# A change to a kernel

A Trainium2 kernel in Tile. Each change is traced through the code before it is run; then its result is given, and at the end why.

## The inputs

From the reference program:

~~~python
D_MODEL = 1024
BATCH = 1
SEQ = 128
DEPTH = 2
DEC_BATCH = 1
DEC_SEQ = 512
PAST_LEN = 128
GRID_W = 64
N_EVEN = (DEPTH + 1) // 2
N_ODD = DEPTH // 2
N_DIR = 2
CONV_W = D_MODEL
CONV_TAPS = 3
WKV_W = D_MODEL
WKV_HEAD_DIM = 64
WKV_HEADS = WKV_W // WKV_HEAD_DIM
DECAY_RANK = 64
ICLR_RANK = 64
GN_EPS = 64e-5
GLA_HEADS = 4
GLA_DK_TOTAL = D_MODEL // 2
GLA_DV_TOTAL = D_MODEL
GLA_DK = GLA_DK_TOTAL // GLA_HEADS
GLA_DV = GLA_DV_TOTAL // GLA_HEADS
GLA_GATE_RANK = 16
GLA_GATE_NORM = 16.0
GLA_CHUNK = 64
EVEN_IN = 4 * CONV_W + 4 * WKV_W
ODD_IN = 2 * GLA_DK_TOTAL + 2 * GLA_DV_TOTAL
EVEN_SPLITS = [CONV_W, 2 * CONV_W, 3 * CONV_W, 4 * CONV_W, 4 * CONV_W + WKV_W, 4 * CONV_W + 2 * WKV_W, 4 * CONV_W + 3 * WKV_W]
ODD_SPLITS = [GLA_DK_TOTAL, 2 * GLA_DK_TOTAL, 2 * GLA_DK_TOTAL + GLA_DV_TOTAL]
NORM_EPS = 1e-6
kernel_name = 'bidir_conv_rwkv7_gla_diffusion_step'
~~~

The reference program's inputs, by name, type and shape:

~~~text
x_prompt: float32 [1, 128, 1024]
x_sample: float32 [1, 512, 1024]
state_wkv: float32 [1, 1, 2, 16, 64, 64]
state_gla: float32 [1, 1, 2, 4, 128, 256]
c: float32 [1, 1024]
c_ctx: float32 [1024]
norm_g: float32 [2, 1024]
ada_w: float32 [2, 1024, 3072]
ada_b: float32 [2, 3072]
final_g: float32 [1024]
e_w_in: float32 [1, 1024, 8192]
e_w_out: float32 [1, 2048, 1024]
conv_w: float32 [1, 3, 1024]
wkv_w0: float32 [1, 2, 1024]
wkv_w1: float32 [1, 2, 1024, 64]
wkv_w2: float32 [1, 2, 64, 1024]
wkv_a0: float32 [1, 2, 1024]
wkv_a1: float32 [1, 2, 1024, 64]
wkv_a2: float32 [1, 2, 64, 1024]
wkv_k_k: float32 [1, 1024]
wkv_k_a: float32 [1, 1024]
wkv_r_k: float32 [1, 16, 64]
wkv_ln_w: float32 [1, 1024]
wkv_ln_b: float32 [1, 1024]
o_w_in: float32 [1, 1024, 3072]
o_w_out: float32 [1, 1024, 1024]
gla_gk1: float32 [1, 2, 1024, 16]
gla_gk2: float32 [1, 2, 16, 512]
gla_gk_b: float32 [1, 2, 512]
gla_g_norm: float32 [1, 256]
~~~

## The kernel

This version passes the check below.

~~~python
import math
from contextlib import ExitStack
import concourse.bass as bass
import concourse.tile as tile
from concourse import mybir
from concourse._compat import with_exitstack
F32 = mybir.dt.float32
F32R = mybir.dt.float32r
AF = mybir.ActivationFunctionType
ALU = mybir.AluOpType
AX = mybir.AxisListType
PSUM = bass.MemoryType.PSUM
P = 128
D = 1024
KT = 8
TOK = 640
HT = 320
NCH = 20
C = 32
CW = math.exp(-0.5)
PCOLS = {}
_off = 0
for _n, _w in (("cc", 16), ("ng", 16), ("adab", 48), ("convw", 24), ("w0", 16), ("a0", 16),
               ("kk", 8), ("ka", 8), ("rk", 8), ("lnw", 8), ("lnb", 8), ("gkb", 8)):
    PCOLS[_n] = _off
    _off += _w
NPC = _off
CCOLS = {}
_off = 0
for _n, _w in (("id", 128), ("E", 32), ("mk", 128), ("sm", 322), ("hs", 2), ("bo", 128)
               ):
    CCOLS[_n] = _off
    _off += _w
NCC = _off
@with_exitstack
def tile_trunk(ctx, tc, A, O):
    nc = tc.nc
    V, S, G, T = nc.vector, nc.scalar, nc.gpsimd, nc.tensor
    def mm(*a, **kw):
        tc.keep_in_program_order(T.matmul(*a, **kw))
    def tr(*a, **kw):
        tc.keep_in_program_order(T.transpose(*a, **kw))
    CH, EV, SPL, PRE, FIN = 0, 1000, 2000, 3000, 4000
    def prio(x):
        tc.cur_priority = int(x)
    cst = ctx.enter_context(tc.tile_pool(name="cst", bufs=1))
    psM = ctx.enter_context(tc.tile_pool(name="psM", bufs=2, space=PSUM))
    psE = ctx.enter_context(ExitStack())
    psD = psE.enter_context(tc.tile_pool(name="psD", bufs=3, space=PSUM))
    psC = psE.enter_context(tc.tile_pool(name="psC", bufs=1, space=PSUM))
    def pd(name):
        return psD.tile([P, 512], F32, tag="d", name=name)
    def pm(name):
        return psM.tile([P, 512], F32, tag="m", name=name)
    drp = ctx.enter_context(tc.tile_pool(name="drp", bufs=1, space=bass.MemoryType.DRAM))
    oT = drp.tile([2 * D, TOK], F32, name="oT")
    con = cst.tile([P, NCC], F32, name="con")
    nc.sync.dma_start(con, A["consts"])
    prm = cst.tile([P, NPC], F32, name="prm")
    nc.sync.dma_start(prm, A["params"])
    def cc(n, w, o=0):
        return con[:, CCOLS[n] + o:CCOLS[n] + o + w]
    def pc(n, i, w=1):
        return prm[:, PCOLS[n] + i:PCOLS[n] + i + w]
    ident = cc("id", 128)
    der = cst.tile([P, 104], F32, name="der")
    V.tensor_scalar(der[:, 0:32], pc("w0", 0, 32), 0.5, None, op0=ALU.mult)
    V.tensor_scalar(der[:, 32:40], pc("ka", 0, 8), 0.5, None, op0=ALU.mult)
    V.tensor_scalar(der[:, 40:48], pc("ka", 0, 8), -0.5, 1.0, op0=ALU.mult, op1=ALU.add)
    V.tensor_scalar(der[:, 48:72], pc("rk", 0, 24), 0.5, None, op0=ALU.mult)
    V.tensor_scalar(der[:, 72:96], pc("convw", 0, 24), 0.5, None, op0=ALU.mult)
    cf = cst.tile([P, 16], F32, name="cf")
    cth = cst.tile([P, 16], F32, name="cth")
    S.activation(cth, pc("cc", 0, 16), AF.Tanh, scale=0.5)
    V.tensor_scalar(cth, cth, 0.5, 0.5, op0=ALU.mult, op1=ALU.add)
    V.tensor_tensor(cf, cth, pc("cc", 0, 16), op=ALU.mult)
    mhalf = cst.tile([P, 64], F32, name="mhalf")
    G.memset(mhalf, -0.5)
    mod = [cst.tile([P, 24, 2], F32, name=f"mod{l}") for l in range(2)]
    mul = [cst.tile([P, 8, 2], F32, name=f"mul{l}") for l in range(2)]
    e0 = ctx.enter_context(ExitStack())
    wp = e0.enter_context(tc.tile_pool(name="wp", bufs=1))
    hp_ = e0.enter_context(tc.tile_pool(name="hpool", bufs=1))
    def wraw(name):
        return wp.tile([P, 2, P], F32, tag="wraw", bufs=4, name=name)
    def ada(l, n):
        ps = pm(f"pada{l}_{n}")
        for q in range(4):
            w = wraw(f"wada{l}_{n}_{q}")
            nc.sync.dma_start(w, A["ada"][l, n, :, 2 * q:2 * q + 2])
            for k in range(2):
                kk = 2 * q + k
                T.matmul(ps[:, 0:2], w[:, k], cf[:, 2 * kk:2 * kk + 2], start=kk == 0, stop=kk == 7)
        V.tensor_tensor(mod[l][:, n], ps[:, 0:2], pc("adab", l * 24 + n).to_broadcast([P, 2]), op=ALU.add)
        if 8 <= n < 16:
            V.tensor_scalar(mul[l][:, n - 8], mod[l][:, n], 1.0, pc("ng", l * 8 + n - 8), op0=ALU.add, op1=ALU.mult)
    hh = hp_.tile([P, KT, TOK], F32R, name="hh")
    hl = hp_.tile([P, KT, TOK], F32R, name="hl")
    ex = e0.enter_context(ExitStack())
    xp = ex.enter_context(tc.tile_pool(name="xp", bufs=1))
    xt = xp.tile([P, 5, D], F32, name="xt")
    nc.scalar.dma_start(xt[:, 0], A["x_prompt"][0])
    nc.scalar.dma_start(xt[:, 1:5], A["x_sample"][0].rearrange("(t p) d -> p t d", p=P))
    ss = xp.tile([P, 5], F32, name="ss")
    rs = xp.tile([P, 5], F32, name="rs")
    for t in range(5):
        sq = xp.tile([P, D], F32, tag="sq", bufs=2, name=f"sq{t}")
        S.activation(sq, xt[:, t], AF.Square, accum_out=ss[:, t:t + 1])
    V.tensor_scalar(ss, ss, 1.0 / D, 1e-6, op0=ALU.mult, op1=ALU.add)
    G.tensor_tensor(rs, ss, mhalf[:, 0:5], op=ALU.pow)
    for t in range(5):
        V.tensor_scalar(xt[:, t], xt[:, t], rs[:, t:t + 1], None, op0=ALU.mult)
    for n in range(16):
        ada(0, n)
    for k in range(KT):
        pt = pd(f"pxT{k}")
        pt2 = pm(f"pxTp{k}")
        for t in range(5):
            o = pt[:, 128 * (t - 1):128 * t] if t else pt2[:, 0:128]
            T.transpose(o, xt[:, t, k * P:(k + 1) * P], ident)
        hf = xp.tile([P, TOK], F32, tag="hf", bufs=2, name=f"hf{k}")
        for (a, b, j) in ((0, 128, 0), (128, 640, 1)):
            src = pt[:, 0:512] if j else pt2[:, 0:128]
            V.tensor_scalar(hf[:, a:b], src, mul[0][:, k, j:j + 1], mod[0][:, k, j:j + 1], op0=ALU.mult, op1=ALU.add)
        S.activation(hh[:, k], hf, AF.Copy)
        V.tensor_tensor(hl[:, k], hf, hh[:, k].bitcast(F32), op=ALU.subtract)
    ex.close()
    def split_w(pool, w, bufs, name):
        hi = pool.tile(list(w.shape), F32R, tag="whi", bufs=bufs, name="wh_" + name)
        lo = pool.tile(list(w.shape), F32R, tag="wlo", bufs=bufs, name="wl_" + name)
        S.activation(hi, w, AF.Copy)
        G.tensor_tensor(lo, w, hi.bitcast(F32), op=ALU.subtract)
        return lo, hi
    def dense(src, name, evac):
        ws = []
        pr = tc.cur_priority
        prio(SPL)
        for q in range(4):
            w = wraw(f"wr_{name}_{q}")
            nc.sync.dma_start(w, src[:, 2 * q:2 * q + 2])
            ws.append(split_w(wp, w, 6, f"{name}_{q}"))
        prio(pr)
        for s in range(2):
            ps = pd(f"pd_{name}_{s}")
            t = slice(s * HT, (s + 1) * HT)
            for kk in range(KT):
                lo, hi = ws[kk // 2][0][:, kk % 2], ws[kk // 2][1][:, kk % 2]
                mm(ps[:, 0:HT], hi, hh[:, kk, t], start=kk == 0, stop=False)
                yield 134
                mm(ps[:, 0:HT], hi, hl[:, kk, t], start=False, stop=False)
                yield 134
                mm(ps[:, 0:HT], lo, hh[:, kk, t], start=False, stop=kk == KT - 1)
                if kk == KT - 1:
                    prio(EV)
                    evac(ps[:, 0:HT], t)
                    prio(pr)
                yield 134
    def run(g):
        for _ in g:
            pass
    def evac_act(dst, func=AF.Copy, **kw):
        return lambda ps, t: S.activation(dst[:, t], ps, func, **kw)
    def v2(t):
        return t.rearrange("p (s x) -> p s x", s=2)
    L0 = e0
    el = L0.enter_context(tc.tile_pool(name="el", bufs=1))
    wk = L0.enter_context(tc.tile_pool(name="wk", bufs=1))
    def et(tag, name, bufs=1):
        return el.tile([P, TOK], F32, tag=tag, bufs=bufs, name=name)
    hr1 = wk.tile([P, TOK], F32, name="hr1")
    ha1 = wk.tile([P, TOK], F32, name="ha1")
    run(dense(A["w1"], "w1", evac_act(hr1, AF.Tanh)))
    run(dense(A["a1"], "a1", evac_act(ha1)))
    Ai = wk.tile([P, C, C], F32, name="Ai")
    At = wk.tile([P, 240], F32, name="At")
    gst = wk.tile([P, 40], F32, name="gst")
    def lanes_of(s):
        r = [(0, 0, 4 + s), (1, 1, 19 - s)]
        if s < 4:
            r.append((2, 0, s))
        elif s >= 12:
            r.append((2, 1, 15 - s))
        return r
    adaq = [(0, n) for n in range(16, 24)] + [(1, n) for n in range(24)]
    def ada_next():
        ada(*adaq.pop(0))
    def conv_tile(j):
        b = {}
        def u():
            y0 = b["y"] = et("cy", f"cy{j}")
            yield from dense(A["ew"][j], f"u{j}", evac_act(y0))
        def gc():
            y0, cv = b["y"], et("cv", f"cv{j}")
            b["c"] = cv
            yield from dense(A["ew"][16 + j], f"gc{j}", lambda ps, t: V.tensor_tensor(y0[:, t], ps, y0[:, t], op=ALU.mult))
            w = [der[:, 72 + t * 8 + j:72 + t * 8 + j + 1] for t in range(3)]
            G.tensor_scalar(cv, y0, w[1], None, op0=ALU.mult)
            yr = y0.rearrange("p (r x) -> p r x", x=64)
            cr = cv.rearrange("p (r x) -> p r x", x=64)
            V.scalar_tensor_tensor(cr[:, :, 1:], yr[:, :, :-1], w[0], cr[:, :, 1:], op0=ALU.mult, op1=ALU.add)
            V.scalar_tensor_tensor(cr[:, :, :-1], yr[:, :, 1:], w[2], cr[:, :, :-1], op0=ALU.mult, op1=ALU.add)
            V.scalar_tensor_tensor(cv[:, 64:65], y0[:, 63:64], w[0], cv[:, 64:65], op0=ALU.mult, op1=ALU.add)
            V.scalar_tensor_tensor(cv[:, 63:64], y0[:, 64:65], w[2], cv[:, 63:64], op0=ALU.mult, op1=ALU.add)
        def gb():
            cv = b["c"]
            yield from dense(A["ew"][8 + j], f"gb{j}", lambda ps, t: V.tensor_tensor(cv[:, t], ps, cv[:, t], op=ALU.mult))
        def zc():
            y0, cv = b["y"], b["c"]
            def zev(ps, t):
                S.activation(y0[:, t], ps, AF.Tanh, scale=0.5)
                V.scalar_tensor_tensor(cv[:, t], y0[:, t], 1.0, cv[:, t], op0=ALU.add, op1=ALU.mult)
                V.tensor_tensor(cv[:, t], ps, cv[:, t], op=ALU.mult)
            yield from dense(A["ew"][24 + j], f"zc{j}", zev)
            G.dma_start(oT[j * P:(j + 1) * P], cv)
        return [u, gc, gb, zc]
    st = {}
    def p_k(hp):
        k = et("k", f"k{hp}")
        st[hp] = dict(k=k)
        yield from dense(A["ew"][40 + hp], f"k{hp}", evac_act(k))
    def p_r(hp):
        r = et("r", f"r{hp}")
        st[hp]["r"] = r
        yield from dense(A["ew"][32 + hp], f"r{hp}", evac_act(r))
    def p_v(hp):
        v = et("v", f"v{hp}", 2)
        st[hp]["v"] = v
        yield from dense(A["ew"][48 + hp], f"v{hp}", evac_act(v))
    def p_lr(hp):
        w2 = wp.tile([P, 2, P], F32, tag="w2", bufs=1, name=f"w2_{hp}")
        nc.sync.dma_start(w2[:, 0], A["w2"][:, hp * P:(hp + 1) * P])
        nc.sync.dma_start(w2[:, 1], A["a2"][:, hp * P:(hp + 1) * P])
        lw, ta = [], []
        for d in range(2):
            for (lst, i, src, boff, tg) in ((lw, 0, hr1, 0, "lw"), (ta, 1, ha1, 16, "ta")):
                o = et(f"{tg}{d}", f"{tg}{hp}_{d}")
                b = der[:, boff + d * 8 + hp:boff + d * 8 + hp + 1]
                for s in range(2):
                    ps = pm(f"plr{hp}_{d}_{tg}_{s}")
                    t = slice(s * HT, (s + 1) * HT)
                    mm(ps[:, 0:HT], w2[64 * d:64 * d + 64, i], src[64 * d:64 * d + 64, t], start=True, stop=True)
                    S.activation(o[:, t], ps[:, 0:HT], AF.Tanh, scale=0.5, bias=b)
                    yield 270
                lst.append(o)
        for d in range(2):
            G.tensor_scalar(lw[d], lw[d], -0.5 * CW, -0.5 * CW, op0=ALU.mult, op1=ALU.add)
            for t in (slice(0, HT), slice(HT, TOK)):
                m, x = cc("sm", HT, d), lw[d][:, t]
                if d == 1:
                    m, x = m[:, ::-1], x[:, ::-1]
                V.tensor_tensor_scan(x, m, x, 0.0, op0=ALU.mult, op1=ALU.add)
        st[hp].update(lw=lw, ta=ta)
    def p_kk(hp):
        k = st[hp]["k"]
        kk = et("kk", f"kk{hp}")
        st[hp]["kk"] = kk
        S.activation(kk, k, AF.Square, scale=pc("kk", hp))
        pss = pm(f"pss{hp}")
        for t in range(5):
            mm(pss[:, 2 * t:2 * t + 2], kk[:, t * P:(t + 1) * P], cc("hs", 2), start=True, stop=True)
        rn = el.tile([P, 10], F32, tag="rn", name=f"rn{hp}")
        V.tensor_scalar(rn, pss[:, 0:10], 1e-24, None, op0=ALU.max)
        G.tensor_tensor(rn, rn, mhalf[:, 0:10], op=ALU.pow)
        rnb = et("gn", f"rnb{hp}")
        V.tensor_copy(rnb.rearrange("p (a x) -> p a x", x=64), rn.unsqueeze(2).to_broadcast([P, 10, 64]))
        st[hp]["rnb"] = rnb
        yield 1000
    def p_kb(hp):
        k, kk, rnb = (st[hp][i] for i in ("k", "kk", "rnb"))
        for (t0, t1) in ((0, 3), (3, 5)):
            prb = pm(f"prb{hp}_{t0}")
            for t in range(t0, t1):
                tr(prb[:, (t - t0) * P:(t - t0 + 1) * P], rnb[:, t * P:(t + 1) * P], ident)
            u = slice(t0 * P, t1 * P)
            V.scalar_tensor_tensor(kk[:, u], k[:, u], pc("kk", hp), prb[:, 0:(t1 - t0) * P], op0=ALU.mult, op1=ALU.mult)
            yield 300
        q = st[hp]
        q["PC"] = wk.tile([P, 16, 3], F32, tag="PC", bufs=2, name=f"PC{hp}")
        q["ar"] = wk.tile([P, 2, NCH, 2, C], F32, tag="ar", bufs=2, name=f"ar{hp}")
        q["bk"] = wk.tile([P, 2, NCH, 2, C], F32, tag="bk", bufs=2, name=f"bk{hp}")
        q["G"] = wk.tile([P, 2, NCH, 2, C], F32, tag="G", bufs=2, name=f"G{hp}")
        q["W"] = wk.tile([P, 16, 3, 64], F32, tag="W", bufs=2, name=f"W{hp}")
    def v3(t, c0, c1):
        return t[:, c0 * C:c1 * C].rearrange("p (c x) -> p c x", x=C)
    def expand(hp, d, c0, c1):
        q = st[hp]
        r, k, kk, lw, ta = q["r"], q["k"], q["kk"], q["lw"][d], q["ta"][d]
        n, nt = c1 - c0, (c1 - c0) * C
        u = slice(c0 * C, c1 * C)
        nm = f"{hp}_{d}_{c0}"
        Pq = el.tile([P, 10 * C], F32, tag="Pq", bufs=1, name="Pq" + nm)
        iP = el.tile([P, 10 * C], F32, tag="iP", bufs=1, name="iP" + nm)
        S.activation(Pq, lw[:, u], AF.Exp)
        S.activation(iP, lw[:, u], AF.Exp, scale=-1.0)
        P3, kk3, r3 = v3(Pq, 0, n), v3(kk, c0, c1), v3(r, c0, c1)
        iP3, ta3, b13 = v3(iP, 0, n), v3(ta, c0, c1), v3(Pq, 0, n)
        PC, ar, bk = q["PC"], q["ar"][:, d, c0:c1], q["bk"][:, d, c0:c1]
        if d == 0:
            V.tensor_tensor(ar[:, :, 0, 1:], kk3[:, :, 1:], P3[:, :, :-1], op=ALU.mult)
            V.tensor_copy(ar[:, :, 0, 0:1], kk3[:, :, 0:1])
            end = P3[:, :, 31]
            if c0 == 0:
                V.tensor_copy(PC[:, 0:4, 2], end[:, 0:4])
                V.tensor_copy(PC[:, 0:6, 0], end[:, 4:10])
            else:
                V.tensor_copy(PC[:, 6:16, 0], end)
        else:
            V.tensor_tensor(ar[:, :, 0, :-1], kk3[:, :, :-1], P3[:, :, 1:], op=ALU.mult)
            V.tensor_copy(ar[:, :, 0, 31:32], kk3[:, :, 31:32])
            end = P3[:, :, 0]
            if c0 == 0:
                V.tensor_copy(PC[:, 12:16, 2], end[:, 0:4][:, ::-1])
                V.tensor_copy(PC[:, 10:16, 1], end[:, 4:10][:, ::-1])
            else:
                V.tensor_copy(PC[:, 0:10, 1], end[:, ::-1])
        V.tensor_tensor(ar[:, :, 1], r3, P3, op=ALU.mult)
        V.scalar_tensor_tensor(Pq, ta[:, u], 1.0, kk[:, u], op0=ALU.add, op1=ALU.mult)
        G.tensor_scalar(ta[:, u], ta[:, u], der[:, 32 + hp:33 + hp], der[:, 40 + hp:41 + hp], op0=ALU.mult, op1=ALU.add)
        V.scalar_tensor_tensor(bk[:, :, 0], b13, 0.5, iP3, op0=ALU.mult, op1=ALU.mult)
        V.tensor_tensor(ta[:, u], ta[:, u], k[:, u], op=ALU.mult)
        V.tensor_tensor(bk[:, :, 1], ta3, iP3, op=ALU.mult)
        for a0 in range(0, n, 5):
            ps = pm(f"pG{nm}_{a0}")
            for i in range(5):
                for h in range(2):
                    R = slice(64 * h, 64 * h + 64)
                    mm(ps[R, 64 * i:64 * i + 64], bk[R, a0 + i].rearrange("p a x -> p (a x)"),
                             ar[R, a0 + i].rearrange("p a x -> p (a x)"), start=True, stop=True)
            dst = q["G"][:, d, c0 + a0:c0 + a0 + 5].rearrange("p c a x -> p c (a x)")
            V.tensor_tensor(dst, ps[:, 0:320].rearrange("p (c x) -> p c x", x=64),
                            cc("mk", 64, 64 * d).unsqueeze(1).to_broadcast([P, 5, 64]), op=ALU.mult)
            yield 520
    def vrows(hp):
        q = st[hp]
        v, W = q["v"], q["W"]
        ps = pm(f"pVs{hp}")
        for t in range(4):
            tr(ps[:, P * t:P * t + P], v[:, (t + 1) * P:(t + 2) * P], ident)
        pv = ps.rearrange("p (t h x) -> p t h x", t=4, h=2)
        pp = pm(f"pVp{hp}")
        for c in range(4):
            tr(pp[0:32, P * c:P * c + P], v[:, c * C:(c + 1) * C], ident)
        pq = pp[0:32].rearrange("p (c h x) -> p c h x", c=4, h=2)
        for h in range(2):
            w = W[64 * h + 32:64 * h + 64]
            for i in range(4):
                S.activation(w[:, i:i + 13:4, 0], pv[32 * i:32 * i + 32, :, h], AF.Copy)
                S.activation(w[:, 3 - i:16 - i:4, 1][:, ::-1], pv[32 * i:32 * i + 32, :, h], AF.Copy)
            S.activation(w[:, 0:4, 2], pq[:, :, h], AF.Copy)
            S.activation(w[:, 12:16, 2][:, ::-1], pq[:, :, h], AF.Copy)
        yield 850
    def bonus(hp):
        q = st[hp]
        ta, r, v = q["ta"], q["r"], q["v"]
        V.tensor_tensor(ta[0], ta[0], ta[1], op=ALU.add)
        V.tensor_tensor(r, ta[0], r, op=ALU.mult)
        rkb = el.tile([P, P], F32, tag="rkb", name=f"rkb{hp}")
        V.tensor_scalar(rkb, cc("bo", 128), der[:, 48 + hp:49 + hp], None, op0=ALU.mult)
        bz = v
        for s in range(2):
            t = slice(s * HT, (s + 1) * HT)
            pb = pm(f"pbn{hp}_{s}")
            mm(pb[:, 0:HT], rkb, r[:, t], start=True, stop=True)
            V.tensor_tensor(bz[:, t], pb[:, 0:HT], v[:, t], op=ALU.mult)
            yield 540
        q["bz"] = bz
    def inv_a(hp):
        Gt = st[hp]["G"]
        gaf = Gt.rearrange("p d c a x -> p (d c a x)")
        for b in range(2):
            ps = pm(f"pA{hp}_{b}")
            for i in range(16):
                t = 16 * b + i
                for d in range(2):
                    for h in range(2):
                        o = t + 512 * d
                        mm(ps[64 * d + 32 * h:64 * d + 32 * h + 32, i * C:(i + 1) * C],
                                 gaf[64 * h:64 * h + 32, o:o + 64 * 31 + 1:64], cc("E", 32)[64 * h:64 * h + 32],
                                 start=True, stop=True)
            pA = ps.rearrange("p (t i) -> p t i", i=C)
            S.activation(Ai[0:64, 16 * b:16 * b + 16], pA[0:64], AF.Copy)
            S.activation(Ai[64:128, :, 16 * b:16 * b + 16], pA[64:128].rearrange("p t i -> p i t"), AF.Copy)
            yield 2100
        for i in range(1, C - 1):
            n = C - 1 - i
            tt = At[:, 0:n * i].rearrange("p (a b) -> p a b", b=i)
            V.tensor_tensor(tt, Ai[:, i + 1:, i:i + 1].to_broadcast([P, n, i]),
                            Ai[:, i:i + 1, 0:i].to_broadcast([P, n, i]), op=ALU.mult)
            V.tensor_tensor(Ai[:, i + 1:, 0:i], Ai[:, i + 1:, 0:i], tt, op=ALU.add)
        af = Ai.rearrange("p a b -> p (a b)")
        V.memset(af[:, 0:C * C:C + 1], 1.0)
    def inv_t(hp):
        Gt = st[hp]["G"]
        af = Ai.rearrange("p a b -> p (a b)")
        ps = pm(f"pTf{hp}")
        for g in range(8):
            tr(ps[:, 64 * g:64 * g + 64], af[0:64, g * 128:(g + 1) * 128], ident[0:64, 0:64])
        pv = ps.rearrange("p (t h c) -> p t h c", t=8, h=2)
        for i in range(4):
            for h in range(2):
                dst = Gt[64 * h:64 * h + 32, 0, :, 0, i::4].rearrange("p c t -> p t c")
                S.activation(dst, pv[32 * i:32 * i + 32, :, h, 0:20], AF.Copy)
        yield 430
        for b in range(4):
            ps = pm(f"pTb{hp}_{b}")
            for i in range(8):
                t = 8 * b + i
                tr(ps[0:32, 64 * i:64 * i + 64], af[64:128, t:t + 32 * 31 + 1:32], ident[64:128, 64:128])
            pv = ps[0:32].rearrange("p (t h c) -> p t h c", t=8, h=2)
            for h in range(2):
                dst = Gt[64 * h:64 * h + 32, 1, :, 0, 8 * b:8 * b + 8].rearrange("p c t -> p t c")
                S.activation(dst, pv[:, :, h, 12:32], AF.Copy)
            yield 430
    def chain_init(hp):
        X = wk.tile([P, 3, 64], F32, tag="X", bufs=2, name=f"X{hp}_i")
        nc.sync.dma_start(X[:, 0:2], A["swkv"][hp])
        G.memset(X[:, 2], 0.0)
        oac = wk.tile([P, NCH, 64], F32, tag="oac", bufs=2, name=f"oac{hp}")
        st[hp]["X"], st[hp]["oac"] = X, oac
    HS = (slice(0, 64), slice(64, 128))
    HU = (slice(0, 32), slice(64, 96))
    HV = (slice(32, 64), slice(96, 128))
    def chain_step(hp, s, gap):
        q = st[hp]
        X, oac, PC, ar, bkc, Gt, W = q["X"], q["oac"], q["PC"], q["ar"], q["bk"], q["G"], q["W"]
        lanes = lanes_of(s)
        nl = len(lanes)
        upd = lanes if s < 15 else lanes[2:]
        l0 = upd[0][0]
        bt = wk.tile([P, 3, 64], F32, tag="bkt", bufs=2, name=f"bkt{hp}_{s}")
        pb = psC.tile([64, 3, 128], F32, tag="pbk", name=f"pbk{hp}_{s}")
        for (l, d, c) in upd:
            tr(pb[:, l], bkc[:, d, c].rearrange("p a x -> p (a x)"), ident)
        for h in range(2):
            S.activation(bt[HS[h], l0:nl], pb[:, l0:nl, 64 * h:64 * h + 64], AF.Copy)
        pa = psC.tile([P, 3, 64], F32, tag="pa", name=f"pa{hp}_{s}")
        pu = psC.tile([P, 2, 3, 64], F32, tag="pu", name=f"pu{hp}_{s}")
        for (l, d, c) in lanes:
            if l == 2 and s in (0, 12):
                continue
            for h in range(2):
                mm(pa[HS[h], l], ar[HS[h], d, c].rearrange("p a x -> p (a x)"), X[HS[h], l], start=l == 0, stop=False)
        for (l, d, c) in lanes:
            for h in range(2):
                mm(pa[HU[h], l], Gt[HV[h], d, c, 0], W[HV[h], s, l], start=False, stop=l == nl - 1)
        gap()
        rh = wk.tile([P, 3, 64], F32, tag="rh", bufs=2, name=f"rh{hp}_{s}")
        S.activation(rh[HU[0], 0:nl], pa[HU[0], 0:nl], AF.Copy)
        V.tensor_copy(rh[HU[1], 0:nl], pa[HU[1], 0:nl])
        for (l, d, c) in lanes:
            for h in range(2):
                mm(pu[HU[h], 0, l], Gt[HU[h], d, c, 0], rh[HU[h], l], start=True, stop=True)
        gap()
        S.activation(W[HU[0], s, 0:nl], pu[HU[0], 0, 0:nl], AF.Copy, scale=-1.0)
        V.tensor_scalar(W[HU[1], s, 0:nl], pu[HU[1], 0, 0:nl], -1.0, None, op0=ALU.mult)
        for (l, d, c) in upd:
            for h in range(2):
                mm(pu[HS[h], 1, l], bt[HS[h], l], W[HS[h], s, l], start=True, stop=True)
        for (l, d, c) in lanes:
            for h in range(2):
                mm(pa[HV[h], l], Gt[HS[h], d, c, 1], W[HS[h], s, l], start=False, stop=l == nl - 1)
        gap()
        Xn = wk.tile([P, 3, 64], F32, tag="X", bufs=2, name=f"X{hp}_{s}")
        V.tensor_tensor(Xn[:, l0:nl], pu[:, 1, l0:nl], X[:, l0:nl], op=ALU.add)
        V.tensor_tensor(Xn[:, l0:nl], Xn[:, l0:nl], PC[:, s, l0:nl].unsqueeze(2).to_broadcast([P, nl - l0, 64]), op=ALU.mult)
        if s == 11:
            G.memset(Xn[:, 2], 0.0)
        q["X"] = Xn
        if s in (3, 15):
            G.dma_start(O["nswkv"][hp, :, s // 8], Xn[:, 2])
        a, b = 4 + s, 19 - s
        if a < b:
            S.activation(oac[:, a:b + 1:b - a], pa[:, 0:2], AF.Copy)
        else:
            V.tensor_tensor(oac[:, b:a + 1:a - b], pa[:, 1::-1], oac[:, b:a + 1:a - b], op=ALU.add)
        if s < 4:
            S.activation(oac[:, s], pa[:, 2], AF.Copy)
        elif s >= 12:
            V.tensor_tensor(oac[:, 15 - s], pa[:, 2], oac[:, 15 - s], op=ALU.add)
    def p_z(hp):
        sz = et("sz", f"sz{hp}")
        def zev(ps, t):
            S.activation(sz[:, t], ps, AF.Tanh, scale=0.5)
            V.scalar_tensor_tensor(sz[:, t], sz[:, t], 1.0, ps, op0=ALU.add, op1=ALU.mult)
        st[hp]["sz"] = sz
        yield from dense(A["ew"][56 + hp], f"zw{hp}", zev)
    def fin_s(hp):
        q = st[hp]
        oac, sz = q["oac"], q["sz"]
        gn = et("gn", f"gn{hp}")
        q["gn"] = gn
        mu, va = gst[:, 0:20], gst[:, 20:40]
        V.tensor_reduce(mu, oac, axis=AX.X, op=ALU.add)
        V.tensor_scalar(mu, mu, 1.0 / 64, None, op0=ALU.mult)
        V.tensor_tensor(oac, oac, mu.unsqueeze(2).to_broadcast([P, NCH, 64]), op=ALU.subtract)
        g6 = gn.rearrange("p (c x) -> p c x", x=64)
        for i in range(2):
            S.activation(g6, oac[:, 10 * i:10 * i + 10], AF.Square)
            V.tensor_reduce(va[:, 10 * i:10 * i + 10], g6, axis=AX.X, op=ALU.add)
        V.tensor_scalar(va, va, 1.0 / 64, 64e-5, op0=ALU.mult, op1=ALU.add)
        G.tensor_tensor(va, va, mhalf[:, 0:20], op=ALU.pow)
        V.tensor_tensor(oac, oac, va.unsqueeze(2).to_broadcast([P, NCH, 64]), op=ALU.mult)
    def fin_t(hp):
        q = st[hp]
        oac, sz, gn = q["oac"], q["sz"], q["gn"]
        g3 = gn.rearrange("p (c x) -> p c x", x=C)
        for c0 in range(0, NCH, 4):
            ps = pm(f"pgn{hp}_{c0}")
            for i in range(4):
                tr(ps[0:64, P * i:P * i + P], oac[:, c0 + i], ident)
            pv = ps[0:64].rearrange("p (c x) -> p c x", x=P)
            for h in range(2):
                S.activation(g3[HS[h], c0:c0 + 4], pv[:, :, 64 * h + 32:64 * h + 64], AF.Identity,
                             scale=der[HS[h], 56 + hp:57 + hp], bias=der[HS[h], 64 + hp:65 + hp])
            yield 430
        V.tensor_tensor(gn, gn, q["bz"], op=ALU.add)
        V.tensor_tensor(gn, gn, sz, op=ALU.mult)
        G.dma_start(oT[D + hp * P:D + (hp + 1) * P], gn)
    NHP = 8
    M = 1000000
    conv = [g for j in range(8) for g in conv_tile(j)]
    DC = KT * 6 * 134
    def it_head(n):
        if n >= NHP:
            return [], [], []
        return [(PRE, DC, p_k(n))], [(PRE, 2160, p_lr(n))], [(PRE, 1000, p_kk(n))]
    def it_exp(n, d):
        return [(PRE, 1040, expand(n, d, c0, c0 + 10)) for c0 in (0, 10)]
    def conv_next():
        if conv:
            yield from conv.pop(0)()
    def convs(c):
        return [(FIN, DC, conv_next()) for _ in range(c)]
    def it_body(n, z):
        if n >= NHP:
            return z + convs(len(conv))
        k1, lr1, kk1 = it_head(n + 1)
        b1, b2 = [(PRE, DC, p_r(n)), (PRE, 600, p_kb(n))], [(PRE, DC, p_v(n))]
        return (b1, b2 + it_exp(n, 0) + convs(1) + it_exp(n, 1) + z + [(PRE, 850, vrows(n)), (PRE, 4200, inv_a(n))] + k1
                + [(PRE, 1080, bonus(n))] + lr1 + convs(1) + kk1 + convs(2 if n == 0 else 1) + [(PRE, 2150, inv_t(n))])
    class Fill:
        def __init__(self, items, gaps):
            self.q, self.gaps = list(items), gaps
            self.per = sum(i[1] for i in items) / gaps
            self.credit = 0
        def __call__(self, all_=False):
            self.credit += self.per
            while self.q and (self.credit > 0 or all_):
                prio(self.q[0][0])
                try:
                    self.credit -= next(self.q[0][2])
                except StopIteration:
                    self.q.pop(0)
            prio(CH)
    a, b = it_body(0, convs(2))
    Fill(sum(it_head(0), []) + a + b, 1)(True)
    for hp in range(NHP):
        n = hp + 1
        z = [(FIN, DC, p_z(hp))]
        L = [(FIN, 2150, fin_t(hp - 1))] if hp else []
        if n < NHP:
            a, b = it_body(n, z)
            L = a + L + b
        else:
            L += it_body(n, z)
        f = Fill(L, 48)
        prio(CH)
        chain_init(hp)
        for s in range(16):
            chain_step(hp, s, f)
        f(True)
        prio(FIN)
        fin_s(hp)
    run(fin_t(NHP - 1))
    while adaq:
        ada_next()
    prio(40 * M)
    L0.close()
    def gate_rows(l, gp):
        t = gp.tile([P, 2, D], F32, name=f"gate{l}")
        for j in range(2):
            for half in range(2):
                ps = pm(f"pgate{l}_{j}_{half}")
                for i in range(4):
                    k = 4 * half + i
                    dg = gp.tile([P, P], F32, tag="dg", bufs=2, name=f"dg{l}_{j}_{k}")
                    G.tensor_scalar(dg, ident, mod[l][:, 16 + k, j:j + 1], None, op0=ALU.mult)
                    T.matmul(ps[:, P * i:P * i + P], ones, dg, start=True, stop=True)
                S.activation(t[:, j, 512 * half:512 * half + 512], ps, AF.Copy)
        return t
    def tdense(src, kt, lhs, wpool, accs, name, evac):
        ps = [accs(f"ps_{name}_{t}") for t in range(5)]
        for k in range(kt):
            w = wpool.tile([P, 512], F32, tag="wraw", bufs=3, name=f"wr_{name}_{k}")
            nc.sync.dma_start(w, src[:, k])
            lo, hi = split_w(wpool, w, 3, f"{name}_{k}")
            for t in range(5):
                lh, ll = lhs(k, t)
                T.matmul(ps[t], lh, hi, start=k == 0, stop=False)
                T.matmul(ps[t], ll, hi, start=False, stop=False)
                T.matmul(ps[t], lh, lo, start=False, stop=k == kt - 1)
        for t in range(5):
            evac(t, ps[t])
    psE.close()
    e1 = ctx.enter_context(ExitStack())
    ones = cst.tile([P, P], F32, name="ones")
    G.memset(ones, 1.0)
    x1d = drp.tile([5, P, D], F32, name="x1d")
    psA = e1.enter_context(tc.tile_pool(name="psA", bufs=5, space=PSUM))
    def acc(name):
        return psA.tile([P, 512], F32, tag="acc", name=name)
    w1p = e1.enter_context(tc.tile_pool(name="w1p", bufs=1))
    h1p = e1.enter_context(tc.tile_pool(name="h1p", bufs=1))
    x1p = e1.enter_context(tc.tile_pool(name="x1p", bufs=1))
    g1p = e1.enter_context(tc.tile_pool(name="g1p", bufs=1))
    x1 = x1p.tile([P, 5, D], F32, name="x1")
    eo = e1.enter_context(ExitStack())
    op = eo.enter_context(tc.tile_pool(name="op", bufs=1))
    gt0 = gate_rows(0, op)
    osp = []
    for k in range(16):
        ot = op.tile([P, TOK], F32, tag="ot", bufs=3, name=f"ot{k}")
        nc.sync.dma_start(ot, oT[k * P:(k + 1) * P])
        oh = op.tile([P, TOK], F32R, name=f"oh{k}")
        ol = op.tile([P, TOK], F32R, name=f"ol{k}")
        S.activation(oh, ot, AF.Copy)
        V.tensor_tensor(ol, ot, oh.bitcast(F32), op=ALU.subtract)
        osp.append((oh, ol))
    nc.scalar.dma_start(x1[:, 0], A["x_prompt"][0])
    nc.scalar.dma_start(x1[:, 1:5], A["x_sample"][0].rearrange("(t p) d -> p t d", p=P))
    def resid(gt, n):
        def f(t, ps):
            y = g1p.tile([P, 512], F32, tag="y", bufs=2, name=f"y{n}_{t}_{gt.name}")
            u = slice(512 * n, 512 * n + 512)
            V.tensor_tensor(y, ps, gt[:, min(t, 1), u], op=ALU.mult)
            V.tensor_tensor(x1[:, t, u], x1[:, t, u], y, op=ALU.add)
        return f
    for n in range(2):
        tdense(A["eo"][n], 16, lambda k, t: (osp[k][0][:, t * P:t * P + P], osp[k][1][:, t * P:t * P + P]),
               w1p, acc, f"eo{n}", resid(gt0, n))
    eo.close()
    def rstd(src, n, name, width, eps, pool):
        s1 = pool.tile([P, n], F32, tag="ss" + name, bufs=1, name="ss" + name)
        r1 = pool.tile([P, n], F32, tag="rs" + name, bufs=1, name="rs" + name)
        for i in range(n):
            sq = pool.tile([P, width], F32, tag="sqs", bufs=1, name=f"sq{name}{i}")
            S.activation(sq, src(i), AF.Square, accum_out=s1[:, i:i + 1])
        V.tensor_scalar(s1, s1, 1.0 / width, eps, op0=ALU.mult, op1=ALU.add)
        G.tensor_tensor(r1, s1, mhalf[:, 0:n], op=ALU.pow)
        return r1
    hh1 = h1p.tile([P, KT, TOK], F32R, tag="hh", name="hh1")
    hl1 = h1p.tile([P, KT, TOK], F32R, tag="hl", name="hl1")
    en = e1.enter_context(ExitStack())
    np_ = en.enter_context(tc.tile_pool(name="np_", bufs=1))
    r1 = rstd(lambda t: x1[:, t], 5, "n1", D, 1e-6, np_)
    xs = []
    for t in range(5):
        x = np_.tile([P, D], F32, name=f"xs{t}")
        V.tensor_scalar(x, x1[:, t], r1[:, t:t + 1], None, op0=ALU.mult)
        G.dma_start(x1d[t], x1[:, t])
        xs.append(x)
    for k in range(KT):
        pt = acc(f"p1T{k}")
        pt2 = pm(f"p1Tp{k}")
        for t in range(5):
            o = pt[:, 128 * (t - 1):128 * t] if t else pt2[:, 0:128]
            T.transpose(o, xs[t][:, k * P:(k + 1) * P], ident)
        hf = np_.tile([P, TOK], F32, tag="hf", bufs=2, name=f"h1f{k}")
        for (a, b, j) in ((0, 128, 0), (128, 640, 1)):
            src = pt if j else pt2[:, 0:128]
            V.tensor_scalar(hf[:, a:b], src, mul[1][:, k, j:j + 1], mod[1][:, k, j:j + 1], op0=ALU.mult, op1=ALU.add)
        S.activation(hh1[:, k], hf, AF.Copy)
        V.tensor_tensor(hl1[:, k], hf, hh1[:, k].bitcast(F32), op=ALU.subtract)
    en.close()
    el1 = e1.enter_context(ExitStack())
    lp = el1.enter_context(tc.tile_pool(name="lp", bufs=1))
    con1 = lp.tile([P, 898], F32, name="con1")
    nc.sync.dma_start(con1, A["consts1"])
    def dense1(src, name, m, evac):
        ws = []
        for q in range(2):
            w = w1p.tile([P, 4, m], F32, tag="wraw", bufs=3, name=f"wr_{name}_{q}")
            nc.sync.dma_start(w, src[:, 4 * q:4 * q + 4])
            ws.append(split_w(w1p, w, 3, f"{name}_{q}"))
        for s in range(2):
            ps = acc(f"pd_{name}_{s}")
            t = slice(s * HT, (s + 1) * HT)
            for kk in range(KT):
                lo, hi = ws[kk // 4][0][:, kk % 4], ws[kk // 4][1][:, kk % 4]
                T.matmul(ps[0:m, 0:HT], hi, hh1[:, kk, t], start=kk == 0, stop=False)
                T.matmul(ps[0:m, 0:HT], hi, hl1[:, kk, t], start=False, stop=False)
                T.matmul(ps[0:m, 0:HT], lo, hh1[:, kk, t], start=False, stop=kk == KT - 1)
            evac(ps[0:m, 0:HT], t)
    hg = lp.tile([48, TOK], F32, name="hg")
    dense1(A["gk1"], "gk1", 48, lambda ps, t: S.activation(hg[:, t], ps, AF.Copy))
    gk2 = lp.tile([48, 512], F32, name="gk2")
    nc.sync.dma_start(gk2[0:16], A["gk2"][0])
    nc.sync.dma_start(gk2[32:48], A["gk2"][1])
    lg = {}
    for h in range(4):
        for d in range(2):
            t_ = lp.tile([P, TOK], F32, name=f"lg{h}_{d}")
            bcol = pc("gkb", 4 * d + h)
            for s in range(2):
                t = slice(s * HT, (s + 1) * HT)
                ps = acc(f"pgk{h}_{d}_{s}")
                T.matmul(ps[:, 0:HT], gk2[32 * d:32 * d + 16, h * P:h * P + P], hg[32 * d:32 * d + 16, t], start=True, stop=True)
                ea = lp.tile([P, HT], F32, tag="ea", bufs=2, name=f"ea{h}_{d}_{s}")
                S.activation(ea, ps[:, 0:HT], AF.Abs, bias=bcol)
                S.activation(ea, ea, AF.Exp, scale=-1.0)
                S.activation(ea, ea, AF.Ln, bias=1.0)
                V.tensor_scalar(t_[:, t], ps[:, 0:HT], bcol, 0.0, op0=ALU.add, op1=ALU.min)
                V.tensor_tensor(t_[:, t], t_[:, t], ea, op=ALU.subtract)
            x = t_ if d == 0 else t_[:, ::-1]
            V.tensor_tensor_scan(x, con1[:, 0:TOK] if d == 0 else con1[:, 1:TOK + 1][:, ::-1], x, 0.0, op0=ALU.mult, op1=ALU.add)
            lg[h, d] = t_
    vt = lp.tile([P, 5, D], F32, name="vt")
    lhs1 = lambda k, t: (hh1[:, k, t * P:t * P + P], hl1[:, k, t * P:t * P + P])
    for n in range(2):
        tdense(A["ov"][n], 8, lhs1, w1p, acc, f"ov{n}",
               lambda t, ps: S.activation(vt[:, t, 512 * n:512 * n + 512], ps, AF.Copy))
    gnb = lp.tile([P, 256], F32, name="gnb")
    nc.sync.dma_start(gnb, A["gnorm"].partition_broadcast(P))
    G.tensor_scalar(gnb, gnb, 0.5, None, op0=ALU.mult)
    og = x1
    for n in range(2):
        def zev(t, ps):
            o = og[:, t, 512 * n:512 * n + 512]
            S.activation(o, ps, AF.Tanh, scale=0.5)
            V.scalar_tensor_tensor(o, o, 1.0, ps, op0=ALU.add, op1=ALU.mult)
            o3 = o.rearrange("p (h x) -> p h x", h=2)
            V.tensor_tensor(o3, o3, gnb.unsqueeze(1).to_broadcast([P, 2, 256]), op=ALU.mult)
        tdense(A["ov"][2 + n], 8, lhs1, w1p, acc, f"oz{n}", zev)
    ISC = 1.0 / 16.0
    for h in range(4):
        qk = []
        for i in range(2):
            t_ = lp.tile([P, TOK], F32, tag=f"qk{i}", bufs=1, name=f"qk{h}_{i}")
            dense1(A["oqk"][4 * i + h], f"qk{h}_{i}", P,
                   lambda ps, t: S.activation(t_[:, t], ps, AF.Copy, scale=(128.0 ** -0.5) if i == 0 else 1.0))
            qk.append(t_)
        em, el_, qe, ke, Sm = {}, {}, {}, {}, {}
        for d in range(2):
            b3 = lg[h, d].rearrange("p (c x) -> p c x", x=P)
            last = b3[:, :, 127 if d == 0 else 0]
            midc = b3[:, :, 63 if d == 0 else 64]
            mb = lp.tile([P, 3, 5], F32, tag=f"mb{d}", bufs=2, name=f"mb{h}_{d}")
            V.tensor_copy(mb[:, 0], midc)
            V.tensor_tensor(mb[:, 1], last, midc, op=ALU.subtract)
            V.tensor_tensor(b3, b3, mb[:, 0].unsqueeze(2).to_broadcast([P, 5, P]), op=ALU.subtract)
            S.activation(mb[:, 0:2], mb[:, 0:2], AF.Exp, scale=ISC)
            em[d], el_[d] = mb[:, 0], mb[:, 1]
            qe[d] = lp.tile([P, TOK], F32, tag=f"qe{d}", bufs=1, name=f"qe{h}_{d}")
            ke[d] = lp.tile([P, TOK], F32, tag=f"ke{d}", bufs=1, name=f"ke{h}_{d}")
            S.activation(qe[d], lg[h, d], AF.Exp, scale=ISC)
            S.activation(ke[d], lg[h, d], AF.Exp, scale=-ISC)
            V.tensor_tensor(qe[d], qe[d], qk[0], op=ALU.mult)
            V.tensor_tensor(ke[d], ke[d], qk[1], op=ALU.mult)
            for seq in range(2):
                order = ([0] if seq == 0 else [1, 2, 3, 4])[::1 if d == 0 else -1]
                if seq == 1:
                    st0 = lp.tile([P, 256], F32, tag=f"st0{d}", bufs=1, name=f"st0{h}_{d}")
                    nc.sync.dma_start(st0, A["sgla"][d, h])
                    cur = st0
                for ci, c in enumerate(order):
                    lastc = ci == len(order) - 1
                    if seq == 1:
                        sm = lp.tile([P, 256], F32, tag=f"sm{d}_{c}", bufs=1, name=f"sm{h}_{d}_{c}")
                        V.tensor_scalar(sm, cur, em[d][:, c:c + 1], None, op0=ALU.mult)
                        Sm[d, c] = sm
                        if lastc:
                            continue
                    pk = pm(f"pk{h}_{d}_{c}")
                    T.transpose(pk[:, 0:P], ke[d][:, c * P:c * P + P], ident)
                    kt = lp.tile([P, P], F32, tag="kt", bufs=2, name=f"kt{h}_{d}_{c}")
                    S.activation(kt, pk[:, 0:P], AF.Copy)
                    pS = pm(f"pS{h}_{d}_{c}")
                    T.matmul(pS[:, 0:256], kt, vt[:, c, 256 * h:256 * h + 256], start=True, stop=True)
                    nx = lp.tile([P, 256], F32, tag="nx", bufs=2, name=f"nx{h}_{d}_{c}")
                    if seq == 0:
                        V.tensor_scalar(nx, pS[:, 0:256], el_[d][:, c:c + 1], None, op0=ALU.mult)
                        G.dma_start(O["nsgla"][d, h], nx)
                    else:
                        V.tensor_tensor(nx, pS[:, 0:256], sm, op=ALU.add)
                        V.tensor_scalar(nx, nx, el_[d][:, c:c + 1], None, op0=ALU.mult)
                        cur = nx
        sso = lp.tile([P, 5], F32, tag="sso", bufs=2, name=f"sso{h}")
        rso = lp.tile([P, 5], F32, tag="rso", bufs=2, name=f"rso{h}")
        for c in range(5):
            u = slice(c * P, c * P + P)
            pA = pm(f"patt{h}_{c}")
            for d in range(2):
                T.matmul(pA[:, P * d:P * d + P], ke[d][:, u], qe[d][:, u], start=True, stop=True)
            at = lp.tile([P, 2, P], F32, tag="at", bufs=2, name=f"at{h}_{c}")
            V.memset(at, 0.0)
            for d in range(2):
                V.copy_predicated(at[:, d], con1[:, 642 + P * d:642 + P * d + P].bitcast(mybir.dt.uint32), pA[:, P * d:P * d + P])
            V.tensor_tensor(at[:, 0], at[:, 0], at[:, 1], op=ALU.add)
            po = acc(f"po{h}_{c}")[:, 0:256]
            T.matmul(po, at[:, 0], vt[:, c, 256 * h:256 * h + 256], start=True, stop=c == 0)
            if c > 0:
                for d in range(2):
                    T.matmul(po, qe[d][:, u], Sm[d, c], start=False, stop=d == 1)
            sq = lp.tile([P, 256], F32, tag="osq", bufs=1, name=f"osq{h}_{c}")
            S.activation(sq, po, AF.Square, accum_out=sso[:, c:c + 1])
            V.tensor_scalar(rso[:, c:c + 1], sso[:, c:c + 1], 1.0 / 256, 1e-6, op0=ALU.mult, op1=ALU.add)
            G.tensor_tensor(rso[:, c:c + 1], rso[:, c:c + 1], mhalf[:, 0:1], op=ALU.pow)
            o = og[:, c, 256 * h:256 * h + 256]
            V.scalar_tensor_tensor(o, po, rso[:, c:c + 1], o, op0=ALU.mult, op1=ALU.mult)
    el1.close()
    f1p = e1.enter_context(tc.tile_pool(name="f1p", bufs=1))
    gt1 = gate_rows(1, f1p)
    fgb = f1p.tile([P, D], F32, name="fgb")
    nc.sync.dma_start(fgb, A["final_g"].partition_broadcast(P))
    oh1 = h1p.tile([P, KT, TOK], F32R, tag="hh", name="oh1")
    ol1 = h1p.tile([P, KT, TOK], F32R, tag="hl", name="ol1")
    for k in range(KT):
        pt = acc(f"poT{k}")
        pt2 = pm(f"poTp{k}")
        for (src, t0, n, ps) in ((og, 1, 4, pt), (og, 0, 1, pt2)):
            for i in range(n):
                T.transpose(ps[:, P * i:P * i + P], og[:, t0 + i, k * P:k * P + P], ident)
            u = slice(t0 * P, (t0 + n) * P)
            S.activation(oh1[:, k, u], ps[:, 0:n * P], AF.Copy)
            V.tensor_tensor(ol1[:, k, u], ps[:, 0:n * P], oh1[:, k, u].bitcast(F32), op=ALU.subtract)
    for t in range(5):
        nc.sync.dma_start(x1[:, t], x1d[t])
    for n in range(2):
        tdense(A["oo"][n], 8, lambda k, t: (oh1[:, k, t * P:t * P + P], ol1[:, k, t * P:t * P + P]),
               w1p, acc, f"oo{n}", resid(gt1, n))
    r2 = rstd(lambda t: x1[:, t], 5, "fin", D, 1e-6, f1p)
    for t in range(5):
        y = f1p.tile([P, D], F32, tag="yo", bufs=2, name=f"yo{t}")
        V.scalar_tensor_tensor(y, x1[:, t], r2[:, t:t + 1], fgb, op0=ALU.mult, op1=ALU.mult)
        nc.sync.dma_start(O["yp"] if t == 0 else O["ys"][(t - 1) * P:t * P], y)
def pack(inputs):
    import numpy as np
    f = np.float32
    g = {k: np.asarray(v) for k, v in inputs.items()}
    A = {}
    A["x_prompt"] = np.ascontiguousarray(g["x_prompt"])
    A["x_sample"] = np.ascontiguousarray(g["x_sample"])
    col = lambda a: np.asarray(a).reshape(-1, P).T
    cc = np.stack([g["c_ctx"].reshape(8, P), g["c"].reshape(8, P)], 1).reshape(16, P).T
    parts = [cc, col(g["norm_g"]), col(g["ada_b"]), col(g["conv_w"][0]), col(g["wkv_w0"][0]), col(g["wkv_a0"][0]),
             col(g["wkv_k_k"][0]), col(g["wkv_k_a"][0]), col(g["wkv_r_k"][0]), col(g["wkv_ln_w"][0]),
             col(g["wkv_ln_b"][0]), col(g["gla_gk_b"][0])]
    A["params"] = np.ascontiguousarray(np.concatenate(parts, 1))
    assert A["params"].shape == (P, NPC)
    con = np.zeros((P, NCC), f)
    def put(n, a):
        con[:, CCOLS[n]:CCOLS[n] + a.shape[1]] = a
    put("id", np.eye(P, dtype=f))
    p = np.arange(P)
    i = p % 32
    E = np.zeros((P, 32), f)
    E[p, i] = -1.0
    put("E", E)
    t = np.arange(32)
    for d in range(2):
        lt = (i[:, None] < t[None]) if d == 0 else (i[:, None] > t[None])
        eq = i[:, None] == t[None]
        con[:, CCOLS["mk"] + 64 * d:CCOLS["mk"] + 64 * d + 64] = np.concatenate([lt, lt | eq], 1).astype(f)
    sm = np.ones((P, 322), f)
    sm[:, 0::32] = 0.0
    put("sm", sm)
    sg = np.ones((P, 642), f)
    sg[:, 0::128] = 0.0
    j, tt = np.arange(P)[:, None], np.arange(P)[None]
    A["consts1"] = np.concatenate([sg, (j <= tt).astype(f), (j >= tt).astype(f)], 1)
    hs = np.zeros((P, 2), f)
    hs[:64, 0] = 1
    hs[64:, 1] = 1
    put("hs", hs)
    put("bo", np.kron(np.eye(2, dtype=f), np.ones((64, 64), f)))
    A["consts"] = con
    def blocks(w, n):
        k = w.shape[0] // P
        return np.ascontiguousarray(w.reshape(k, P, w.shape[1] // n, n).transpose(2, 1, 0, 3))
    A["ada"] = np.stack([blocks(g["ada_w"][l], P) for l in range(2)])
    A["ew"] = blocks(g["e_w_in"][0], P)
    for n in ("w1", "a1"):
        A[n] = np.ascontiguousarray(g["wkv_" + n][0].reshape(2, 8, P, 64).transpose(2, 1, 0, 3).reshape(P, 8, 128))
    for n in ("w2", "a2"):
        A[n] = np.ascontiguousarray(g["wkv_" + n][0].reshape(128, D))
    ow = g["o_w_in"][0]
    A["oqk"] = blocks(ow[:, :1024], P)
    A["ov"] = blocks(ow[:, 1024:], 512)
    A["eo"] = blocks(g["e_w_out"][0], 512)
    A["oo"] = blocks(g["o_w_out"][0], 512)
    gk1 = np.zeros((8, P, 48), f)
    gk1[:, :, 0:16] = g["gla_gk1"][0, 0].reshape(8, P, 16)
    gk1[:, :, 32:48] = g["gla_gk1"][0, 1].reshape(8, P, 16)
    A["gk1"] = np.ascontiguousarray(gk1.transpose(1, 0, 2))
    A["gk2"] = np.ascontiguousarray(g["gla_gk2"][0])
    A["gnorm"] = np.ascontiguousarray(g["gla_g_norm"][0])
    A["final_g"] = np.ascontiguousarray(g["final_g"])
    A["sgla"] = np.ascontiguousarray(g["state_gla"][0, 0])
    sw = g["state_wkv"][0, 0]
    A["swkv"] = np.ascontiguousarray(sw.reshape(2, 8, 2, 64, 64).transpose(1, 2, 4, 0, 3).reshape(8, P, 2, 64))
    return A
_OUTS = (("yp", (P, D)), ("ys", (4 * P, D)), ("nswkv", (8, P, 2, 64)), ("nsgla", (2, 4, P, 256)))
def kernel(**inputs):
    import numpy as np
    import concourse.bacc as bacc
    from concourse.bass_utils import run_bass_kernel_spmd
    nc = bacc.Bacc("TRN2", target_bir_lowering=False, num_devices=1)
    arrays, A, O = {}, {}, {}
    for name, a in pack(inputs).items():
        arrays[f"in_{name}_dram"] = a
        A[name] = nc.dram_tensor(f"in_{name}_dram", a.shape, mybir.dt.from_np(a.dtype), kind="ExternalInput").ap()
    for i, (name, shape) in enumerate(_OUTS):
        O[name] = nc.dram_tensor(f"out_{i}_dram", shape, F32, kind="ExternalOutput").ap()
    with tile.TileContext(nc) as tc:
        tile_trunk(tc, A, O)
    r = run_bass_kernel_spmd(nc, [arrays], core_ids=[0]).results[0]
    yp, ys, sw, sg = (np.asarray(r[f"out_{i}_dram"]) for i in range(4))
    sw = sw.reshape(8, 2, 64, 2, 64).transpose(3, 0, 1, 4, 2).reshape(1, 1, 2, 16, 64, 64)
    return (yp.reshape(1, P, D), ys.reshape(1, 4 * P, D), np.ascontiguousarray(sw), sg.reshape(1, 1, 2, 4, P, 256))
~~~

## The check

Each version is built for the chip and then run in the instruction-level simulator with its race detector on. The run must end, and the outputs must be finite and agree with the reference within bounds. A version can fail by a data race, a semaphore race, a deadlock, NaN or inf, wrong values, a read of memory that it has not written, or a refusal by the build. The simulator fills memory that was never written with NaN and refuses most reads of bytes that still belong to an earlier tile. Tile gives a tile its slot at its first write; tiles of one tag take their slots in the order in which the code first writes them, while other ready work may be reordered; a deadlock over slots is found when the kernel is built.

## Change 1, to the kernel above

~~~diff
--- before.py
+++ after.py
@@ -531,13 +531,13 @@
             yield from conv.pop(0)()
     def convs(c):
         return [(FIN, DC, conv_next()) for _ in range(c)]
-    def it_body(n, z):
+    def it_body(n, f, z):
         if n >= NHP:
-            return z + convs(len(conv))
+            return f + z + convs(len(conv))
         k1, lr1, kk1 = it_head(n + 1)
-        b1, b2 = [(PRE, DC, p_r(n)), (PRE, 600, p_kb(n))], [(PRE, DC, p_v(n))]
-        return (b1, b2 + it_exp(n, 0) + convs(1) + it_exp(n, 1) + z + [(PRE, 850, vrows(n)), (PRE, 4200, inv_a(n))] + k1
-                + [(PRE, 1080, bonus(n))] + lr1 + convs(1) + kk1 + convs(2 if n == 0 else 1) + [(PRE, 2150, inv_t(n))])
+        return ([(PRE, DC, p_r(n)), (PRE, 600, p_kb(n)), (PRE, DC, p_v(n))] + it_exp(n, 0) + convs(1) + it_exp(n, 1)
+                + [(PRE, 4200, inv_a(n))] + k1 + [(PRE, 850, vrows(n))] + f + [(PRE, 1080, bonus(n))] + lr1 + z
+                + kk1 + convs(2) + [(PRE, 2150, inv_t(n))])
     class Fill:
         def __init__(self, items, gaps):
             self.q, self.gaps = list(items), gaps
@@ -552,17 +552,9 @@
                 except StopIteration:
                     self.q.pop(0)
             prio(CH)
-    a, b = it_body(0, convs(2))
-    Fill(sum(it_head(0), []) + a + b, 1)(True)
+    Fill(sum(it_head(0), []) + it_body(0, [], convs(2)), 1)(True)
     for hp in range(NHP):
-        n = hp + 1
-        z = [(FIN, DC, p_z(hp))]
-        L = [(FIN, 2150, fin_t(hp - 1))] if hp else []
-        if n < NHP:
-            a, b = it_body(n, z)
-            L = a + L + b
-        else:
-            L += it_body(n, z)
+        L = it_body(hp + 1, [(FIN, 2150, fin_t(hp - 1))] if hp else [], [(FIN, DC, p_z(hp))])
         f = Fill(L, 48)
         prio(CH)
         chain_init(hp)
~~~

### Trace

1. Hunks in order.
- `it_body(n, f, z)`: new parameter `f`. For `n >= NHP` it returns `f + z + convs(len(conv))`. The body becomes one list: `p_r, p_kb, p_v`, expand d=0, a conv, expand d=1, `inv_a`, `k1`, `vrows`, `f`, `bonus`, `lr1`, `z`, `kk1`, `convs(2)`, `inv_t`. Touched are, among others, el tags `r`, `v`, `k`, `kk`, `gn`, `sz`, `lw*`, `ta*`, wk tags `W`, `G`, `oac`, PSUM tags `d` and `m`, and the conv count.
- The prologue calls `it_body(0, [], convs(2))` in one Fill.
- In the loop, `L` is built by one call. `fin_t(hp - 1)` used to stand between `p_kb(n)` and `p_v(n)` and now stands after `vrows(n)`. No shape, DMA or instruction operand changes.

2. Conv count: does the list of generators still run out correctly? `conv` holds 8*4 = 32. Body 0 takes 1+2+2 = 5 (it was 6). Each of bodies 1 to 7 takes 1+2 = 3, so 5+21 = 26 are gone after body 7. `convs(len(conv))` is evaluated when `it_body(8, ...)` is built, after the hp=6 fill has drained with `f(True)`, so it sees 6 and emits 6. All 32 run, in pop order, so `cy` and `cv` keep their order.

3. `z` after `lr1`: can `sz` (one buffer) collide? `sz(hp)` is first written in iteration hp by `p_z(hp)`. The last reader of `sz(hp-1)` is `V.tensor_tensor(gn, gn, sz, op=ALU.mult)` in `fin_t(hp-1)`, which `f` places earlier in the same list. `fin_s(hp)` fetches `q["sz"]` after `f(True)`, and by then the key exists. The order is sound.

4. `gn` (one buffer, shared by `rnb` and `gn`). The first-write order is `rnb1`, then `gn0` from `fin_s(0)`, then `rnb2`. In iteration 1, `p_kb(1)` has already read `rnb1` in which list? `rnb(1)` comes from `kk1` in body 0, and `p_kb(1)` is in body 1, which runs in the hp=0 loop. So `rnb1` is read in hp=0, and `rnb2` is written at the end of body 1, before `fin_s(0)` writes `gn0`. `rnb2` is read by `p_kb(2)`, second in the list of hp=1, by `tr(prb..., rnb...)`. `gn0` is written by Scalar and Vector work only and can be delayed until that `tr`. `p_kb(2)` does not need `gn0`, so that wait resolves. `rnb3` follows `fin_t(0)` in the hp=1 list, so it has a free slot once `gn0` is stored. No cycle forms on this tag by itself.

5. `k`, `kk`, `r`, `ta`, `lw` (one buffer each). `k(n+1)` is written in `k1`, after both expands of n, the last readers of `k(n)`. `ta(n+1)` and `lw(n+1)` are written in `lr1`, after `bonus(n)` has read `ta[0]`, `ta[1]`. `r(n+1)` is written in the next list, after `bonus(n)`. `kk(n+1)` comes after the expands. All of these keep writer after last reader.

6. `vrows(n)` now comes after `inv_a(n)`. It writes `W[..., 32:64 rows]`; `inv_a` uses `Ai` and `G`. Apart from `con`, which both only read, they share no tile except PSUM tag `m`, which rotates. `W` of n is first read in `chain_step(n, ...)` of the next iteration. Nothing is moved past its reader.

7. `v` has two buffers: `v = et("v", f"v{hp}", 2)`. The Scalar evacuation in `p_v` writes it first. Its last reader is not `bonus`: `bz = v` and `q["bz"] = bz`, so `fin_t` reads it by `V.tensor_tensor(gn, gn, q["bz"], op=ALU.add)`. By hand:
- prologue: `v0` takes one slot.
- hp=0: body 1, `f` is `[]`; `v1` takes the other slot.
- hp=1: body 2, `f = [fin_t(0)]`. `p_v(2)` needs a slot for `v2`. Both are held: `v1` is read by `fin_t(1)` in hp=2, `v0` by `fin_t(0)`.
So `v2` can be written only after `fin_t(0)` has read `bz` of head pair 0. In the old order, `fin_t(0)` stood ahead of `p_v(2)`. Now it stands behind it.

8. Can the scheduler pull `fin_t(0)` forward to free the slot? Its Vector add on `gn` with `q["bz"]` follows the Scalar writes `S.activation(g3[...], pv...)`, which read `ps` filled by `tr(ps[0:64, ...], oac[:, c0 + i], ident)`. `tr` is `tc.keep_in_program_order(T.transpose(...))`, so those transposes stay behind all earlier `mm`/`tr` instructions. Ahead of them in the hp=1 list is `vrows(2)`, whose `tr(ps[:, P * t:P * t + P], v[:, (t + 1) * P:(t + 2) * P], ident)` reads `v2`. `bonus(2)` comes after and does not matter here.

9. The ring: `v2`'s first write waits for release of `v0`; the release waits for the `bz` read in `fin_t(0)`; that waits for the transposes of `fin_t(0)`; these are held behind the `vrows(2)` transposes; these read `v2`. Every edge is printed, and no timing choice breaks it. The other slot of `v` does not help, since `v1` is released only by `fin_t(1)`, a whole iteration later. PSUM tag `m` gives the same order: the `vrows(2)` tiles `pVs2`, `pVp2` are first written before `pgn0_0`.

10. Could something block earlier on PE? `p_v(2)` fills two `pd` tiles whose evacuations cannot run, so two of the three `d` slots stay held; the conv and `k1` denses can pass through the third. PE then stops at `vrows(2)` at the latest. If it stops sooner on `d`, the result is the same ring.

11. `oac` and `W` with two buffers: in iteration hp, `oac(hp)` is written by the chain and `oac(hp-1)` read by `fin_t`, and `chain_init(hp+1)` comes after; this closes. `W(n)` is first written in `vrows(n)`, and `W(n-2)` was last read in `chain_step(n-2, 15)`, an iteration earlier.

12. Weighing: values, operand legality and memory size are untouched, and the other tags keep a good order. The one fault is the slot cycle on `v`, met at hp=1 on every schedule. The forecast is that the build, allocating slots for `v2`, finds a deadlock.

Verdict before the run: it deadlocks (chance of passing: 3 in 100).

### Result

The version deadlocked.

~~~text
DeadlockException: Deadlock detected!
Tile rkb3_6633 (needed by I-6634, InstTensorScalarPtr from kernel.py::358) is waiting for a slot of tag 'rkb' of pool 'el' (bufs=1); all of that tag's slots are held by rkb2_4840.
Tile w2_4_6651 (needed by I-6652, InstDMACopy from kernel.py::231) is waiting for a slot of tag 'w2' of pool 'wp' (bufs=1); all of that tag's slots are held by w2_3_4858.
Tile v2_3882 (needed by I-3967, InstActivation from kernel.py::162) is waiting for a slot of tag 'v' of pool 'el' (bufs=2); all of that tag's slots are held by v0_898, v1_2127.
Tile wh_gc2_2_5100 (needed by I-5102, InstActivation from kernel.py::131) is waiting for a slot of tag 'whi' of pool 'wp' (bufs=6); all of that tag's slots are held by wh_gc2_0_5088, wh_gc2_1_5094, wh_zw1_0_4918, wh_zw1_1_4924, wh_zw1_2_4930, wh_zw1_3_4936.
Tile wr_gb2_2_5251 (needed by I-5252, InstDMACopy from kernel.py::140) is waiting for a slot of tag 'wraw' of pool 'wp' (bufs=4); all of that tag's slots are held by wr_gb2_0_5239, wr_gb2_1_5245, wr_gc2_2_5098, wr_gc2_3_5104.
If the tiles on a line above must be live at the same time, raise bufs= for their tag or give some of them another tag.
  line 906, in kernel: with tile.TileContext(nc) as tc:
~~~

## Trying a fix

Steps 7 to 9 found this ring: `v2_3882` waits for tag `v`, `bufs=2`, held by `v0_898` and `v1_2127`. `fin_t(0)` must be issued before the PE work that needs `v2`; placing `f` between `p_kb(n)` and `p_v(n)` supplies that without a third buffer.

~~~diff
--- before.py
+++ after.py
@@ -536,6 +536,6 @@
             return f + z + convs(len(conv))
         k1, lr1, kk1 = it_head(n + 1)
-        return ([(PRE, DC, p_r(n)), (PRE, 600, p_kb(n)), (PRE, DC, p_v(n))] + it_exp(n, 0) + convs(1) + it_exp(n, 1)
-                + [(PRE, 4200, inv_a(n))] + k1 + [(PRE, 850, vrows(n))] + f + [(PRE, 1080, bonus(n))] + lr1 + z
+        return ([(PRE, DC, p_r(n)), (PRE, 600, p_kb(n))] + f + [(PRE, DC, p_v(n))] + it_exp(n, 0) + convs(1) + it_exp(n, 1)
+                + [(PRE, 4200, inv_a(n))] + k1 + [(PRE, 850, vrows(n))] + [(PRE, 1080, bonus(n))] + lr1 + z
                 + kk1 + convs(2) + [(PRE, 2150, inv_t(n))])
     class Fill:
~~~

The transposes of `fin_t(n - 2)` now precede `p_v(n)`, so its `bz` read can release the older `v` slot. They still follow `p_kb(n)`, which frees `rnb` for `gn`. `sz` and the next `rnb` come later in the list. No space is added. The remaining risk is a second fault hidden in the later `vrows`, later `z` or changed conv spread; their orders by tag look sound. Chance of passing: 93 in 100.

The patched version passed the check.

The run confirms that, with `f` ahead of `p_v(n)`, the build and every check pass; the patched version was not run on a chip. The patch cures the fault and gives up one part of the change, the later place of `fin_t(hp - 1)`. The single list, `vrows(n)` after `k1`, `z` after `lr1` and the new conv counts stay. A third buffer for `v` was not tried, nor was its space.

## Why change 1 failed

The deciding rule is that the reads which release a slot may not queue behind an ordered reader of the tile that waits for that slot. It comes from the code and the message. In the kernel before the change, `a + L + b` protected these lines: `a` ended with `p_kb(n)`, `b` began with `p_v(n)`, and `fin_t(hp - 1)` stood between them.

On a chip. The build stops while the instructions are being ordered, so no program exists and nothing reaches a chip.

The trace in hindsight. The forecast before the first run was right. Steps 7 to 9 decided it, and the patched version, which changes only the place of `f`, passed.

Recounted: 32 conv generators, 5 in body 0, 3 in each of 7 bodies, 6 left. Body 2 then draws `u2`, `gc2`, `gb2`, which agrees with the `gc2` and `gb2` tiles in the message.

Step 10 leaves open whether PE stops earlier on tag `d`; the message lists no tile waiting for a `d` slot.

Step 4 contradicts itself: it first gives the order `rnb1`, `gn0`, `rnb2`, which is false. `kk1` of body 1 writes `rnb2` in the hp=0 list, before `fin_s(0)` writes `gn0`, as the same step says later. The slip does not touch the ring on `v`.

Steps 8 and 9 rest on `tc.keep_in_program_order` doing what its name says. Its body is not printed.

To carry over. When a work list is reordered, follow each tile whose slot is reused through its aliases to its last reader. Where all slots of the tag are held, check that for at least one of them the reads that release it do not depend, through data or a fixed program order, on work that needs the tile waiting for the slot.
